# A change to a kernel

A Trainium2 kernel in raw Bass. Each change is traced through the code before it is run; then its result is given, and at the end why.

## The inputs

From the reference program:

~~~python
D_MODEL = 2048
BATCH = 1
SEQ = 256
DEPTH = 1
GRID_W = 64
CTX_LEN = 256
MIX_WIDTH = D_MODEL
ATT_WIDTH = MIX_WIDTH // 2
RWKV_WIDTH = MIX_WIDTH - ATT_WIDTH
ATT_HEAD_DIM = 128
N_Q_HEADS = ATT_WIDTH // ATT_HEAD_DIM
N_KV_HEADS = 2
GQA_GROUP = N_Q_HEADS // N_KV_HEADS
KV_WIDTH = N_KV_HEADS * ATT_HEAD_DIM
WINDOW = 128
BLOCK = 128
ROPE_BASE = 10000.0
RWKV_HEAD_DIM = 64
N_RWKV_HEADS = RWKV_WIDTH // RWKV_HEAD_DIM
LORA_W = 64
LORA_A = 64
LORA_G = 128
N_DIR = 2
ATT_IN = ATT_WIDTH + 2 * KV_WIDTH
RWKV_IN = 3 * RWKV_WIDTH + N_DIR * (LORA_W + LORA_A) + LORA_G
IN_WIDTH = ATT_IN + RWKV_IN
D_FF = 4 * D_MODEL
N_MOD = 6
NORM_EPS = 1e-6
GN_EPS = 64e-5
kernel_name = 'hybrid_swa_rwkv7_diffusion_block'
_drawn_inputs = setup_inputs
def setup_inputs(seed: int = 0) -> dict:
    key = jax.random.key(seed)
    ks = jax.random.split(key, 32)
    L, D, R = DEPTH, D_MODEL, RWKV_WIDTH
    f32 = jnp.float32
    def nrm(k, shape, scale):
        return jax.random.normal(k, shape, f32) * scale
    def gain(k, shape):
        return 1.0 + nrm(k, shape, 0.02)
    return {
        'x': nrm(ks[0], (BATCH, SEQ, D), 1.0),
        'c': nrm(ks[1], (BATCH, D), 1.0),
        'ctx': nrm(ks[2], (BATCH, CTX_LEN, D), 1.0),
        'c_ctx': nrm(ks[3], (D,), 1.0),
        'w_ada': nrm(ks[4], (L, D, N_MOD * D), D ** -0.5),
        'b_ada': nrm(ks[5], (L, N_MOD * D), 0.01),
        'g_pre_mix': gain(ks[6], (L, D)),
        'g_post_mix': gain(ks[7], (L, D)),
        'g_pre_mlp': gain(ks[8], (L, D)),
        'g_post_mlp': gain(ks[9], (L, D)),
        'w_in': nrm(ks[10], (L, D, IN_WIDTH), D ** -0.5),
        'attn_sink': nrm(ks[11], (L, N_Q_HEADS), 0.5),
        'rwkv_mu_prev': jax.random.uniform(ks[12], (L, RWKV_IN), f32, 0.0, 0.5),
        'rwkv_mu_next': jax.random.uniform(ks[13], (L, RWKV_IN), f32, 0.0, 0.5),
        'rwkv_w0': nrm(ks[14], (L, N_DIR, R), 0.5),
        'rwkv_w2': nrm(ks[15], (L, N_DIR, LORA_W, R), 0.5 * LORA_W ** -0.5),
        'rwkv_a0': nrm(ks[16], (L, N_DIR, R), 0.5),
        'rwkv_a2': nrm(ks[17], (L, N_DIR, LORA_A, R), 0.5 * LORA_A ** -0.5),
        'rwkv_g2': nrm(ks[18], (L, LORA_G, R), LORA_G ** -0.5),
        'rwkv_k_k': 0.85 + nrm(ks[19], (L, R), 0.05),
        'rwkv_k_a': 1.0 + nrm(ks[20], (L, R), 0.05),
        'rwkv_r_k': nrm(ks[21], (L, N_RWKV_HEADS, RWKV_HEAD_DIM), 0.1),
        'rwkv_ln_w': gain(ks[22], (L, R)),
        'rwkv_ln_b': nrm(ks[23], (L, R), 0.01),
        'w_out': nrm(ks[24], (L, D, D), D ** -0.5),
        'w_mlp_in': nrm(ks[25], (L, D, D_FF), D ** -0.5),
        'w_mlp_out': nrm(ks[26], (L, D_FF, D), D_FF ** -0.5),
    }
def setup_inputs(seed=0):
    import zlib
    import numpy as np
    out = dict(_drawn_inputs(seed))
    spreads = {}
    factors = {'b_ada': 3.135,
     'g_pre_mix': 3.761,
     'g_post_mix': 4.946,
     'g_pre_mlp': 19.216,
     'g_post_mlp': 60.556,
     'attn_sink': 8.0,
     'rwkv_ln_w': 113.61,
     'rwkv_ln_b': 200.0,
     'rwkv_k_k': 4.992}
    for name, (base, spread) in spreads.items():
        noise = np.random.default_rng([zlib.crc32(name.encode()), seed]).standard_normal(out[name].shape)
        drawn = base * np.exp(spread * noise) if base else spread * noise
        out[name] = jnp.asarray(drawn.astype(out[name].dtype))
    for name, factor in factors.items():
        out[name] = (out[name] * factor).astype(out[name].dtype)
    return out
~~~

## The kernel

This version passes the check below. Parts that the changes do not touch are left out, as marked.

~~~python
from contextlib import ExitStack
import numpy as np
import concourse.bass as bass
from concourse import mybir
F32 = mybir.dt.float32
F32R = mybir.dt.float32r
ALU = mybir.AluOpType
ACT = mybir.ActivationFunctionType
AX = mybir.AxisListType
P = 128
D = 2048
KT = D // P
SEQ, CTX = 256, 256
TOK = CTX + SEQ
NQ, NKV, HD = 8, 2, 128
GQ = NQ // NKV
ATT_IN = NQ * HD + 2 * NKV * HD
N_ADA = 6 * D // P
SLAB = 27
T_R, T_K, T_V, T_W, T_A, T_G = 0, 8, 16, 24, 25, 26
FT = 8
L = 64
NCH = TOK // L
HC = NCH // 2
LEVELS = 5
F_FF = 4 * D // P
SLOT = 2048
# ... lines 28 to 33 left out
V_C, V_CC, V_GMIX, V_GMLP = 0, 16, 32, 48
M_SH1, M_SC1, M_GT1, M_SH2, M_SC2, M_GT2 = (16 * k for k in range(6))
# ... lines 36 to 40 left out
    ident = np.eye(P, dtype=f)
# ... lines 42 to 73 left out
class Chain:
    def __init__(self, eng, sem):
        self.eng, self.sem, self.base, self.n = eng, sem, 0, 0
    def link(self, ins):
        ins.then_inc(self.sem, 1)
        self.n += 1
        self.eng.wait_ge(self.sem, self.base + self.n)
    def enter(self, i, per):
        self.outer, self.per, self.n0 = self.base, per, self.n
        self.base = self.outer + self.n + i * per
        self.n = 0
    def leave(self, turns):
        assert self.n == self.per, (self.n, self.per)
        self.base, self.n = self.outer + self.n0 + turns * self.per, 0
def build_program(nc, x, c, ctx_tok, c_ctx, w_ada, b_ada, g_pre_mix, g_post_mix, g_pre_mlp, g_post_mlp,
# ... lines 89 to 91 left out
    with stack:
        sem = lambda name: stack.enter_context(nc.semaphore(name))
        PS = [stack.enter_context(nc.psum_tensor(f"bank{b}", [P, 512], F32)) for b in range(8)]
        end = [16512]
        def place(name, shape, dtype=F32, offset=None):
            size = 4 * int(np.prod(shape[1:]))
            size = (size + 31) // 32 * 32
            if offset is None:
                offset = end[0]
                end[0] += size
            assert offset + size <= nc.sbuf_usable_end, (name, offset, size)
            return nc.alloc_sbuf_tensor_at(name, shape, dtype, offset=offset)
        class Region:
            def __init__(self, offset, size):
                self.at, self.end = offset, offset + size
            def place(self, name, shape, dtype=F32):
                size = (4 * int(np.prod(shape[1:])) + 31) // 32 * 32
                assert self.at + size <= self.end, (name, self.at, size, self.end)
# ... lines 110 to 115 stand in the diff
            at[0] += n
            return rec[:, at[0] - n:at[0]]
        ident, ones_bd = cols(P), cols(P)
# ... lines 119 to 125 left out
        vec = place("vec", [P, 64])
        bada = place("bada", [P, N_ADA])
        modc = place("modc", [P, N_ADA, 2])
        silc = place("silc", [P, KT, 2])
# ... lines 130 to 138 stand in the diff
        SZ_A, SZ_B = 64 * 1024, 45 * 1024 + 64
        reg_b = reg_a + SZ_A
        reg_c = reg_b + SZ_B
        SZ_C = nc.sbuf_usable_end - reg_c
# ... lines 143 to 147 left out
        s_kv = rb.place("s_kv", [P, 2 * FT, TOK])
        s_w = rb.place("s_w", [P, TOK])
        s_a = rb.place("s_a", [P, TOK])
        s_g = rb.place("s_g", [P, SEQ])
        rc = Region(reg_c, SZ_C)
# ... lines 153 to 160 stand in the diff
        xs = xa.place("xs", [P, 4, D])
        prow = xa.place("prow", [P, 3, P])
# ... lines 163 to 168 stand in the diff
        rot1 = rr.place("rot1", [P, 512])
        rot2 = rr.place("rot2", [P, 512])
        mixt = nc.alloc_sbuf_tensor_at("mixt", [P, KT, SEQ], F32, offset=reg_a)
# ... lines 172 to 204 left out
        U_ = [gc.place(f"U{d}", [P, P]) for d in range(2)]
        P_ = [gh.place(f"P{d}", [P, P]) for d in range(2)]
        yb = gc.place("yb", [P, 2, SEQ])
        pc = gc.place("pc", [P, 10])
# ... lines 209 to 223 stand in the diff
        junk2 = nc.alloc_sbuf_tensor_at("junk2", [P, D], F32, offset=reg_a + 54 * 1024)
        ffo = nc.alloc_sbuf_tensor_at("ffo", [P, 2, D], F32, offset=reg_a)
        junk3 = nc.alloc_sbuf_tensor_at("junk3", [P, D], F32, offset=reg_a + 16 * 1024)
        fin = nc.alloc_sbuf_tensor_at("fin", [P, 2, D], F32, offset=reg_b)
# ... lines 228 to 234 stand in the diff
        ss_done, sq_done, xhat_done = sem("squares_summed"), sem("root_done"), sem("tokens_normed")
        xT_done, hm_done, hh_done, hl_done = sem("tokens_transposed"), sem("modulated"), sem("h_high"), sem("h_low")
        whi_ready, wlo_ready, w_used = sem("weights_high"), sem("weights_low"), sem("weights_used")
        ctx_out, rot_out = sem("context_kv_out"), sem("latent_qkv_out")
# ... lines 239 to 241 left out
        a_qh, a_qT, a_qTo, a_sc, a_lg = sem("q_head_copied"), sem("q_transposed"), sem("qT_out"), sem("scores_done"), sem("negmax_ready")
# ... lines 243 to 258 left out
        d_gp, d_dg, d_gm, d_gt, d_x, d_x1 = sem("gpost_landed"), sem("gate_diag"), sem("gate_rows"), sem("gate_ready"), sem("x_again"), sem("x1_ready")
        d_tr, d_hm, d_hh, d_hl = sem("x1_transposed"), sem("x1_modulated"), sem("h2_high"), sem("h2_low")
        e_re, e_ff = sem("mlp_relu"), sem("mlp_squared")
# ... lines 262 to 265 left out
        pe_go, pool_go = sem("tensor_goes_on"), sem("gpsimd_goes_on")
# ... lines 267 to 270 left out
        STREAMS = [(d, g) for d in range(2) for g in range(2)]
        halves = [slice(L * h, L * h + L) for h in range(2)]
# ... lines 273 to 281 stand in the diff
        w_in2 = w_in[0]
        v_slab = w_in2[:, ATT_IN:].rearrange("(k p) f -> p k f", p=P)
# ... lines 284 to 299 stand in the diff
                sp.dma_start(raw[kt % 2][:, 0:ATT_IN], w_in2[kt * P:(kt + 1) * P, 0:ATT_IN]).then_inc(raw_landed[kt % 2], 16)
            def load_tile(m, i, view, col):
                slot_free(m, i)
                sp.dma_start(raw[m % 2][:, :].rearrange("p (k f) -> p k f", k=KT), view[:, :, bass.ds(col, P)]
                             ).then_inc(raw_landed[m % 2], 16)
# ... lines 305 to 310 left out
            def load_rows(m0, n, w):
                with sp.Fori(0, n // 2) as i:
                    for j in range(2):
                        slot_free(m0 + j, i)
# ... lines 315 to 323 stand in the diff
                sp.dma_start(out[0, t * P:(t + 1) * P, :], fin[:, t, :]).then_inc(o_st, 16)
            sp.wait_ge(o_st, 32)
# ... lines 326 to 331 stand in the diff
                pool.wait_ge(a_qT, h + 1)
                pool.sem_inc(pool_go, 1)
                pool.tensor_copy(qh[:, :, :], qtk[:, :, bass.ds(h * HD, HD)]).then_inc(a_qh, 1)
# ... lines 335 to 360 left out
        def _(act):
# ... lines 362 to 371 left out
            act.dma_start(prow[0:N_ADA, 2, :], b_ada[0].rearrange("(k p) -> k p", p=P)).then_inc(s_rows, 16)
            for t in range(2):
                act.dma_start(xs[:, t, :], ctx_tok[0, t * P:(t + 1) * P, :]).then_inc(s_x, 16)
# ... lines 375 to 381 stand in the diff
            A(stat[:, 0:32], vec[:, 0:32], ACT.Sigmoid).then_inc(silu_sig, 1)
            act.wait_ge(s_x, 64)
            act.wait_ge(silu_done, 1)
            for t in range(4):
                if t:
                    act.wait_ge(ss_done, t)
# ... lines 388 to 406 stand in the diff
            for m in range(KT):
                high(m, 0, ATT_IN)
# ... lines 409 to 411 left out
            act.wait_ge(w_used, KT)
            for t in range(2):
                A(ktk[:, t, :], PS[t][:, 0:256], ACT.Copy).then_inc(ctx_out, 1)
# ... lines 415 to 425 left out
            q0, turns, _ = SLAB_LOOPS[0]
# ... lines 427 to 430 left out
            q0, turns, _ = SLAB_LOOPS[1]
            kv = lambda e: s_kv[:, bass.ds(e, 1), :].rearrange("p a n -> p (a n)")
            with act.Fori(0, turns - 1) as i:
                for j in range(2):
                    base(q0 + j, i, kv(2 * i + j), mu0[:, bass.ds(2 * i + T_K + j, 1)])
# ... lines 436 to 441 stand in the diff
            act.wait_ge(s_sink, 16)
            with act.Fori(0, NQ) as h:
                act.wait_ge(a_qT, h + 2)
                A(qT[:, :, :].rearrange("p a n -> p (a n)"), PS[2][:, 0:256], ACT.Copy, scale=float(HD) ** -0.5).then_inc(a_qTo, 1)
                act.wait_ge(a_lg, h + 1)
                for t in range(2):
                    A(sc[:, t, :], sc[:, t, :], ACT.Exp, bias=ast[:, 2 + t:3 + t], accum_out=ast[:, 4 + t:5 + t]).then_inc(a_ex, 1)
                    A(ast[:, 6 + t:7 + t], sink[:, bass.ds(h, 1)], ACT.Exp, bias=ast[:, 2 + t:3 + t]).then_inc(a_ex, 1)
# ... lines 450 to 457 left out
            with act.Fori(0, FT) as i:
# ... lines 459 to 489 left out
                for n in range(NCH):
# ... lines 491 to 493 left out
                    for d in range(2):
                        if n == NCH - 1:
                            continue
                        last = L if d == 0 else 0
                        ck = chunk(d, n)
                        act.wait_ge(c_s, 2 * (NCH - 1) * i + 2 * n + d + 1)
                        A(S_[d][:, :], PS[3 * d + 2][:, 0:P], ACT.Copy, scale=ep[d][:, ck, last:last + 1]).then_inc(c_so, 1)
                act.wait_ge(r_yc, i + 1)
                A(kd[:, 0:SEQ], yb[:, 0, :], ACT.Square).then_inc(r_sq, 1)
# ... lines 503 to 510 stand in the diff
                A(h2h[:, 4 * t:4 * t + 4, :], mixt[:, 4 * t:4 * t + 4, :], ACT.Copy).then_inc(d_mh, 1)
            with act.Fori(0, KT // 2) as i:
                for j in range(2):
                    high(M_OUT + j, i)
            act.wait_ge(w_used, M_IN)
            for t in range(2):
                for b in range(4):
                    A(mm_[:, t, b * 512:(b + 1) * 512], PS[4 * t + b][:, :], ACT.Copy).then_inc(d_out, 1)
# ... lines 519 to 553 left out
            for t in range(2):
                for b in range(4):
                    A(ffo[:, t, b * 512:(b + 1) * 512], PS[4 * t + b][:, :], ACT.Copy).then_inc(o_out, 1)
# ... lines 557 to 560 left out
            A(stat[:, 30:32], stat[:, 28:30], ACT.Sqrt).then_inc(o_ss, 1)
        @block.vector
# ... lines 563 to 569 stand in the diff
            nc.vector.tensor_copy(vec[:, :], PS[0][:, 128:192]).then_inc(prm_done, 1)
            nc.vector.tensor_copy(bada[:, :], PS[0][:, 192:192 + N_ADA]).then_inc(prm_done, 1)
            dve.wait_ge(prm_done, 3)
            ch.link(STT(out=mu0[:, :], in0=prm[:, P_MUP:P_MUP + SLAB], scalar=-1.0, in1=prm[:, P_MUN:P_MUN + SLAB],
                        op0=ALU.mult, op1=ALU.subtract))
            ch.link(TS(mu0[:, :], mu0[:, :], 1.0, None, ALU.add))
# ... lines 576 to 598 stand in the diff
            for kt in range(KT):
                dve.wait_ge(xT_done, kt + 1)
# ... lines 601 to 604 left out
                TS(hmod[:, kt % 2, CTX:TOK], b[:, CTX:TOK], amod[:, 0, kt:kt + 1], modc[:, M_SH1 + kt, 0:1],
                   ALU.mult, ALU.add).then_inc(hm_done, 1)
                if kt:
                    h_low(kt - 1)
            h_low(KT - 1)
            def low(m, i=0, n=SLOT):
# ... lines 611 to 618 stand in the diff
                cs = rope[:, t, 0, :].unsqueeze(1).to_broadcast([P, nh, HD])
                ch.link(TT(rot1[:, 0:n].rearrange("p (h n) -> p h n", h=nh), src.rearrange("p (h n) -> p h n", h=nh), cs, ALU.mult))
                src4 = src.rearrange("p (h a j n) -> p h a j n", h=nh, a=2, j=2)
# ... lines 622 to 627 left out
            dve.wait_ge(w_used, KT)
            dve.wait_ge(s_attc, 16)
            for t in range(2):
                rotate(ktk[:, 2 + t, :], PS[2 + t][:, 0:256], t, NKV)
                ch.link(nc.vector.tensor_copy(vtk[:, 2 + t, :], PS[2 + t][:, 256:512]))
# ... lines 633 to 641 stand in the diff
                dst = dst.rearrange("p (a n) -> p a n", a=n)
                col = lambda b: prm[:, bass.ds(tile + b, 1)]
                ch.link(STT(out=dst[:, :, 1:SEQ], in0=src[:, :, 0:SEQ - 1], scalar=col(P_MUP), in1=dst[:, :, 1:SEQ],
                            op0=ALU.mult, op1=ALU.add))
                STT(out=dst[:, :, 0:SEQ - 1], in0=src[:, :, 1:SEQ], scalar=col(P_MUN), in1=dst[:, :, 0:SEQ - 1],
                    op0=ALU.mult, op1=ALU.add).then_inc(slab_done, 1)
            flat = lambda t, e: t[:, bass.ds(e, 1), :].rearrange("p a n -> p (a n)")
            for q, (tile, dst) in enumerate(zip(SLAB_ORDER, (s_g, s_w, s_a))):
                shift(q, 0, dst[:, :], tile)
            q0, turns, _ = SLAB_LOOPS[0]
            with dve.Fori(0, turns) as i:
                ch.enter(i, 2)
# ... lines 654 to 668 stand in the diff
                for t in range(2):
                    dve.wait_ge(a_sc, 2 * h + t + 1)
                    ins = TT(sc[:, t, :], PS[3 + t][:, :], amask[:, t, :], ALU.add)
# ... lines 672 to 674 left out
                TS(ast[:, 2:4], ast[:, 12:14], -1.0, None, ALU.mult).then_inc(a_lg, 1)
# ... lines 676 to 686 left out
            with dve.Fori(0, FT) as i:
# ... lines 688 to 768 left out
                TS(kd[:, SEQ:TOK], PS[1][:, 0:SEQ], 1.0 / L, GN_EPS, ALU.mult, ALU.add).then_inc(r_vt, 1)
# ... lines 770 to 773 left out
                ch.link(TT(yb[:, 0, :], yb[:, 0, :], yb[:, 1, :], ALU.add))
                dve.wait_ge(g_gg, i + 1)
                TT(flat(mixt, i + NQ), yb[:, 0, :], gg[:, :], ALU.mult).then_inc(ft_done, 1)
# ... lines 777 to 796 stand in the diff
            dve.wait_ge(d_ss, 2)
            TS(stat[:, 14:16], stat[:, 12:14], 1.0 / D, EPS, ALU.mult, ALU.add).then_inc(d_rt, 1)
# ... lines 799 to 814 left out
            for kt in range(KT):
# ... lines 816 to 818 left out
                TS(hm2[:, kt % 2, :], PS[kt % 4][:, 0:SEQ], amod2[:, kt:kt + 1], modc[:, M_SH2 + kt, 0:1], ALU.mult, ALU.add
                   ).then_inc(d_hm, 1)
                if kt:
# ... lines 822 to 830 stand in the diff
            with dve.Fori(0, F_FF // 2 - 1) as i:
                for j in range(2):
# ... lines 833 to 839 left out
            TS(stat[:, 28:30], stat[:, 26:28], 1.0 / D, EPS, ALU.mult, ALU.add).then_inc(o_rt, 1)
            dve.wait_ge(o_ss, 3)
            ch.link(nc.vector.reciprocal(stat[:, 18:20], stat[:, 30:32]))
            for t in range(2):
                ch.link(STT(out=ffo[:, t, :], in0=ffo[:, t, :], scalar=stat[:, 18 + t:19 + t], in1=gates[:, 1, :],
                            op0=ALU.mult, op1=ALU.mult))
                TT(fin[:, t, :], ffo[:, t, :], x1[:, t, :], ALU.add).then_inc(o_fin, 1)
# ... lines 847 to 854 stand in the diff
            tr(PS[0][:, 0:N_PRM], prow[0:N_PRM, 0, :], ident[0:N_PRM, 0:N_PRM])
            tr(PS[0][:, 128:192], prow[0:64, 1, :], ident[0:64, 0:64])
# ... lines 857 to 877 stand in the diff
                    pe.wait_ge(hm_done, kt - 3)
                for t in range(4):
                    t_ = tr(PS[1 + kt % 4][:, t * P:(t + 1) * P], xs[:, t, kt * P:(kt + 1) * P], ident)
                t_.then_inc(xT_done, 1)
            def parts(hi, lo, s, w):
                return ((hi, whi[s][:, w]), (lo, whi[s][:, w]), (hi, wlo[s][:, w]))
            pe.wait_ge(hl_done, KT)
            for kt in range(KT):
# ... lines 886 to 889 left out
                for bank, t, w in groups:
                    ts = slice(t * P, (t + 1) * P)
                    for n, (a_, b_) in enumerate(parts(hth[:, kt, ts], htl[:, kt, ts], s, w)):
                        last = mm(bank[:, :], a_, b_, start=kt == 0 and n == 0, stop=kt == KT - 1 and n == 2)
                last.then_inc(w_used, 1)
            def slab_tile(q, i, tok):
                m = M_SLAB + q
                s = m % 2
                n = tok.stop - tok.start
                pe.wait_ge(wlo_ready, 2 * i + m + 1)
                if q >= 2:
                    pe.wait_ge(slab_done, 2 * i + q - 1)
                else:
                    pe.wait_ge(ctx_out, 2 * q + 2)
                for kt in range(KT):
                    w = slice(kt * P, (kt + 1) * P)
                    for k, (a_, b_) in enumerate(parts(hth[:, kt, tok], htl[:, kt, tok], s, w)):
                        last = mm(PS[q % 2][:, 0:n], b_, a_, start=kt == 0 and k == 0, stop=kt == KT - 1 and k == 2)
                last.then_inc(w_used, 1)
# ... lines 909 to 918 stand in the diff
                for t in range(4):
                    t_ = tr(PS[g][:, t * P:(t + 1) * P], ktk[:, t, g * HD:(g + 1) * HD], ident)
                t_.then_inc(kT_done, 1)
            pe.wait_ge(kT_out, 2)
            for g in range(NKV):
                with pe.Fori(0, GQ) as hh:
                    h = hh + g * GQ
                    pe.wait_ge(a_qh, h + 1)
                    for t in range(2):
                        t_ = tr(PS[2][:, t * P:(t + 1) * P], qh[:, t, :], ident)
# ... lines 929 to 932 left out
                    for t in range(2):
                        pe.wait_ge(a_pr, 2 * h + t + 1)
                        for k in range(4):
                            t_ = tr(PS[5 + t][:, k * P:(k + 1) * P], sc[:, t, k * P:(k + 1) * P], ident)
                        t_.then_inc(a_pT, 1)
                    pe.wait_ge(a_oo, h + 1)
                    for t in range(2):
                        pe.wait_ge(a_pTo, 2 * h + t + 1)
                        for k in range(4):
                            last = mm(PS[7][:, t * P:(t + 1) * P], vtk[:, k, g * HD:(g + 1) * HD], pT[:, t, k * P:(k + 1) * P],
# ... lines 943 to 947 left out
            with pe.Fori(0, FT) as i:
# ... lines 949 to 1006 left out
                for n in range(NCH):
# ... lines 1008 to 1017 left out
                    for d in range(2):
# ... lines 1019 to 1027 left out
                        if n >= HC:
                            last = mm(y, U_[d][:, :], arb[d][:, ck - HC, :], start=False, stop=True)
                            if n == NCH - 1:
                                last.then_inc(c_y, 1)
                        if n < NCH - 1:
                            mm(PS[3 * d + 2][:, 0:P], bbt[d][:, ck, :], U_[d][:, :], start=False, stop=True).then_inc(c_s, 1)
                pe.wait_ge(r_yb, i + 1)
                mm(PS[0][:, :], ones_bd, yb[:, :, :].rearrange("p a n -> p (a n)"), start=True, stop=True).then_inc(r_mu, 1)
# ... lines 1036 to 1045 stand in the diff
                pe.wait_ge(wlo_ready, m + 1)
                for b in range(8):
                    ts = slice(b // 4 * P, (b // 4 + 1) * P)
                    w = slice(b % 4 * 512, b % 4 * 512 + 512)
                    for n, (a_, b_) in enumerate(parts(h2h[:, kt, ts], h2l[:, kt, ts], s, w)):
                        last = mm(PS[b][:, :], a_, b_, start=kt == 0 and n == 0, stop=kt == KT - 1 and n == 2)
                last.then_inc(w_used, 1)
            pe.wait_ge(d_out, 8)
            pe.wait_ge(d_xh, 2)
            for kt in range(KT):
                if kt >= 4:
                    pe.wait_ge(d_hm, kt - 3)
                for t in range(2):
# ... lines 1059 to 1075 stand in the diff
                pe.wait_ge(f_fl, 2 * i + j + 1)
                pe.wait_ge(wlo_ready, 2 * i + m + 1)
                for b in range(8):
                    ts = slice(b // 4 * P, (b // 4 + 1) * P)
                    w = slice(b % 4 * 512, b % 4 * 512 + 512)
                    for n, (a_, b_) in enumerate(parts(fsh[j][:, ts], fsl[j][:, ts], s, w)):
                        last = mm(PS[b][:, :], a_, b_, start=first and n == 0, stop=final and n == 2)
# ... lines 1083 to 1093 left out
def kernel(**inputs):
# ... lines 1095 to 1101 left out
    for name, a in named:
        a = _np.ascontiguousarray(a)
        arrays[f"in_{name}_dram"] = a
        args.append(nc.dram_tensor(f"in_{name}_dram", a.shape, _mybir.dt.from_np(a.dtype), kind="ExternalInput").ap())
    args.append(nc.dram_tensor("out_0_dram", (1, SEQ, D), F32, kind="ExternalOutput").ap())
# ... lines 1107 to 1109 left out
~~~

## The check

Each version is built for the chip and then run in the instruction-level simulator with its race detector on. The run must end, and the outputs must be finite and agree with the reference within bounds. A version can fail by a data race, a semaphore race, a deadlock, NaN or inf, wrong values, a read of memory that it has not written, or a refusal by the build. The simulator fills memory that was never written with NaN and refuses most reads of bytes that still belong to an earlier tile. The race detector takes semaphore waits and drains, with what follows from them, as order. Queue order serves between TensorE's matmuls and transposes, except in the row-tile case below; on another engine it does not order a compute instruction's write after an earlier compute instruction's read, whatever the distance. It also counts as data races, when nothing orders them, two engines on one PSUM bank and 32-partition quadrant, reads included; two matmuls from different row tiles of one tiling mode into one bank and quadrant; and two Pool instructions in which different Q7 cores both read or both write the same 16 partitions, the cores being counted from each operand's start partition. A wait on an engine's compute instruction covers its earlier compute instructions. Most reads of SBUF or PSUM bytes last written under another tensor's name are refused, padding included.

## Change 1, to the kernel above

~~~diff
--- before.py
+++ after.py
@@ -110,6 +110,7 @@
                 t = nc.alloc_sbuf_tensor_at(name, shape, dtype, offset=self.at)
                 self.at += size
                 return t
+        at_rec = end[0]
         rec = place("rec", [P, rec_const.shape[1]])
         at = [0]
         def cols(n):
@@ -130,9 +131,11 @@
         amod = place("amod", [P, 2, KT])
         amod2 = place("amod2", [P, KT])
         stat = place("stat", [P, 32])
+        onec = place("onec", [P, 1])
         sink = place("sink", [P, NQ])
         raw = [place(f"raw{s}", [P, SLOT]) for s in range(2)]
         ring_hl = end[0]
+        ada = [nc.alloc_sbuf_tensor_at(f"ada{s}", [P, SLOT], F32, offset=ring_hl + s * 4 * SLOT) for s in range(4)]
         whi = [place(f"whi{s}", [P, SLOT], F32R) for s in range(2)]
         wlo = [place(f"wlo{s}", [P, SLOT], F32R) for s in range(2)]
         reg_a = end[0]
@@ -153,8 +156,12 @@
         qtk = rc.place("qtk", [P, 2, NQ * HD])
         ktk = rc.place("ktk", [P, 4, NKV * HD])
         vtk = rc.place("vtk", [P, 4, NKV * HD])
+        at_ktr = rc.at
         ktr = rc.place("ktr", [P, NKV, TOK])
         att_c = rc.place("att_c", [P, 2 * TOK + 2 * 2 * HD])
+        mb = [nc.alloc_sbuf_tensor_at("mb0", [P, 2, 512], F32, offset=at_ktr), rc.place("mb1", [P, 2, 512])]
+        macc = [nc.alloc_sbuf_tensor_at(f"macc{g}", [P, 512], F32, offset=reg_b + 12 * 1024 + g * 2048) for g in range(3)]
+        macc.append(rc.place("macc3", [P, 512]))
         amask = att_c[:, 0:2 * TOK].rearrange("p (a n) -> p a n", a=2)
         rope = att_c[:, 2 * TOK:].rearrange("p (t a n) -> p t a n", t=2, a=2)
         xa = Region(reg_b, SZ_B)
@@ -163,6 +170,8 @@
         xb = Region(reg_a, SZ_A)
         modrow = xb.place("modrow", [2, 4096])
         junk = xb.place("junk", [P, D])
+        aacc = xb.place("aacc", [P, 2, 2, 512])
+        pick = xb.place("pick", [P, 2, 2])
         xc = Region(reg_c, SZ_C)
         hmod = xc.place("hmod", [P, 2, TOK])
         rr = Region(reg_b, SZ_B)
@@ -209,15 +218,18 @@
         wsl = gc.place("wsl", [P, 3, P])
         ffh = nc.alloc_sbuf_tensor_at("ffh", [P, F_FF, SEQ], F32, offset=reg_a)
         mm_ = nc.alloc_sbuf_tensor_at("mm_", [P, 2, D], F32, offset=reg_a + 16 * 1024)
-        gpost = nc.alloc_sbuf_tensor_at("gpost", [P, 2, D], F32, offset=reg_a + 32 * 1024)
+        gpost = nc.alloc_sbuf_tensor_at("gpost", [P, D], F32, offset=reg_a + 32 * 1024)
         diag = nc.alloc_sbuf_tensor_at("diag", [P, 2, P], F32, offset=reg_a + 48 * 1024)
-        ones = nc.alloc_sbuf_tensor_at("ones", [P, P], F32, offset=reg_a + 50 * 1024)
+        masks = Region(at_rec + 2 * P * 4, 4 * (rec_const.shape[1] - 2 * P))
+        eb = [masks.place(f"eb{s}", [P, 2, 512]) for s in range(2)]
+        ones = masks.place("ones", [P, P])
         hm2 = nc.alloc_sbuf_tensor_at("hm2", [P, 2, SEQ], F32, offset=reg_a + 52 * 1024)
         er = Region(reg_b, nc.sbuf_usable_end - reg_b)
         h2h = er.place("h2h", [P, KT, SEQ], F32R)
         h2l = er.place("h2l", [P, KT, SEQ], F32R)
         gates = er.place("gates", [P, 2, D])
         x1 = er.place("x1", [P, 2, D])
+        gpost2 = er.place("gpost2", [P, D])
         relu = er.place("relu", [P, 2, SEQ])
         fsh = [er.place(f"fsh{s}", [P, SEQ], F32R) for s in range(2)]
         fsl = [er.place(f"fsl{s}", [P, SEQ], F32R) for s in range(2)]
@@ -228,7 +240,13 @@
         s_const, s_rows, s_x = sem("constants_landed"), sem("param_rows_landed"), sem("tokens_landed")
         s_attc, s_sink = sem("att_constants_landed"), sem("sink_landed")
         raw_landed = [sem(f"raw{s}_landed") for s in range(2)]
-        ada_used = sem("ada_slot_used")
+        ada_landed = [sem(f"ada{s}_landed") for s in range(4)]
+        ada_used, ada_dve, ada_sum, ada_pick = sem("ada_slot_used"), sem("ada_block_summed"), sem("ada_sums_ready"), sem("pick_ready")
+        mb_landed = [sem(f"mod_blocks{s}_landed") for s in range(2)]
+        m_acc, m_red, m_out = sem("mod_block_added"), sem("mod_partitions_summed"), sem("mod_group_out")
+        eb_landed = [sem(f"gate_blocks{s}_landed") for s in range(2)]
+        e_zero, e_bias, e_acc, e_red, e_gt = (sem("gate_zeroed"), sem("gate_bias_landed"), sem("gate_block_added"),
+                                              sem("gate_partitions_summed"), sem("gate2_ready"))
         prm_T, prm_done = sem("params_transposed"), sem("params_in_columns")
         silu_sig, silu_done = sem("silu_sigmoid"), sem("silu_ready")
         row_out, row_T, mod_done = sem("mod_row_out"), sem("mod_transposed"), sem("mod_in_columns")
@@ -273,9 +291,9 @@
         block = stack.enter_context(nc.Block())
         M_ATT, M_SLAB, M_OUT, M_IN, M_MO = 0, KT, KT + SLAB, 2 * KT + SLAB, 2 * KT + SLAB + F_FF
         M_END = M_MO + F_FF
-        ADA_USES = 3 * KT * 2
+        M_GROUPS, M_EARLY = 12, 3
         def landed(m0, i):
-            return m0 % 2, 16 * (ADA_USES // 2 + m0 // 2 + 1 + i)
+            return m0 % 2, 16 * (m0 // 2 + 1 + i)
         SLAB_ORDER = [T_G, T_W, T_A]
         SLAB_LOOPS = [(3, FT // 2, T_R), (3 + FT, FT, T_K)]
         rk_row = r_k.rearrange("a h n -> a (h n)")
@@ -284,16 +302,14 @@
         v_mlp = w_mlp_in[0].rearrange("(k p) f -> p k f", p=P)
         @block.sync
         def _(sp):
-            with sp.Fori(0, 3) as ps:
-                for kt in range(KT):
-                    for h in range(2):
-                        sp.wait_ge(ada_used, ps * (2 * KT) + (2 * kt + h + 1))
-                        sp.dma_start(raw[h][:, :], w_ada[0, kt * P:(kt + 1) * P, bass.ds(ps * 4096 + h * SLOT, SLOT)]
-                                     ).then_inc(raw_landed[h], 16)
+            with sp.Fori(0, KT // 2) as i:
+                for k in range(4):
+                    sp.wait_ge(ada_used, 4 * i + k + 1)
+                    sp.wait_ge(ada_dve, 4 * i + k + 1)
+                    sp.dma_start(ada[k][:, :], w_ada[0, bass.ds(i * (2 * P) + k // 2 * P, P), k % 2 * SLOT:(k % 2 + 1) * SLOT]
+                                 ).then_inc(ada_landed[k], 16)
             def slot_free(m, i=0):
-                if isinstance(i, int) and m < 2:
-                    sp.wait_ge(ada_used, ADA_USES + 2 - 1 + m)
-                else:
+                if not (isinstance(i, int) and m < 2):
                     sp.wait_ge(wlo_ready, 2 * i + (m - 1))
             for kt in range(KT):
                 slot_free(kt)
@@ -315,9 +331,15 @@
                         sp.dma_start(raw[(m0 + j) % 2][:, :], w[bass.ds(i * (2 * P) + j * P, P), :]
                                      ).then_inc(raw_landed[(m0 + j) % 2], 16)
             load_rows(M_OUT, KT, w_out[0])
-            with sp.Fori(0, F_FF // 2) as i:
-                for j in range(2):
-                    load_tile(M_IN + j, i, v_mlp, i * (2 * P) + j * P)
+            for cb in range(4):
+                with sp.Fori(0, KT // 4) as i:
+                    for j in range(4):
+                        load_tile(M_IN + KT * cb + j, 2 * i, v_mlp, i * (4 * P) + (KT * cb + j) * P)
+                        if j % 2 == 0:
+                            sp.wait_ge(e_acc, 4 * i + (KT * cb + j + 2))
+                            sp.dma_start(eb[j // 2][:, :, :], w_ada[0, bass.ds(i * (4 * P) + j * P, 2 * P), M_GT2 * P + cb * 512:
+                                                                    M_GT2 * P + (cb + 1) * 512]
+                                         .rearrange("(k p) f -> p k f", p=P)).then_inc(eb_landed[j // 2], 16)
             load_rows(M_MO, F_FF, w_mlp_out[0])
             for t in range(2):
                 sp.wait_ge(o_fin, t + 1)
@@ -326,6 +348,20 @@
         @block.gpsimd
         def _(pool):
             ch = Chain(pool, pool_s)
+            def mod_load(g, r, free, col):
+                if free is not None:
+                    pool.wait_ge(m_acc, free)
+                pool.dma_start(mb[r % 2][:, :, :], w_ada[0, 2 * r * P:2 * (r + 1) * P, col].rearrange("(k p) f -> p k f", p=P)
+                               ).then_inc(mb_landed[r % 2], 16)
+            pool.wait_ge(ada_used, 2 * KT + 4)
+            pool.wait_ge(hm_done, 1)
+            for g in range(M_EARLY + 1):
+                for r in range(KT // 2):
+                    q = g * (KT // 2) + r
+                    mod_load(g, r, 2 * (q - 1) if q >= 2 else None, slice(M_GT1 * P + g * 512, M_GT1 * P + (g + 1) * 512))
+            with pool.Fori(0, M_GROUPS - M_EARLY - 1) as i:
+                for r in range(KT // 2):
+                    mod_load(0, r, i * KT + ((M_EARLY + 1) * KT + 2 * (r - 1)), bass.ds(i * 512 + (M_GT1 * P + (M_EARLY + 1) * 512), 512))
             pool.wait_ge(rot_out, 1)
             pool.wait_ge(w_used, M_OUT)
             with pool.Fori(0, NQ) as h:
@@ -375,7 +411,6 @@
             for t in range(2):
                 act.dma_start(xs[:, 2 + t, :], x[0, t * P:(t + 1) * P, :]).then_inc(s_x, 16)
             act.dma_start(sink[:, :], attn_sink.to_broadcast([P, NQ])).then_inc(s_sink, 16)
-            act.sem_inc(row_out, 1)
             act.sem_inc(a_oo, 1)
             act.sem_inc(e_re, 2)
             act.wait_ge(prm_done, 3)
@@ -388,19 +423,21 @@
                 A(junk[:, :], xs[:, t, :], ACT.Square, accum_out=stat[:, t:t + 1]).then_inc(ss_done, 1)
             act.wait_ge(x_var, 1)
             A(stat[:, 8:12], stat[:, 4:8], ACT.Sqrt).then_inc(sq_done, 1)
-            with act.Fori(0, 3) as ps:
-                act.wait_ge(ada_used, ps * (2 * KT) + (2 * KT + 2))
-                act.wait_ge(row_T, ps + 1)
-                for b in range(8):
-                    A(modrow[:, b * 512:(b + 1) * 512], PS[b][0:2, :], ACT.Copy).then_inc(row_out, 1)
+            act.wait_ge(ada_used, 2 * KT + 4)
+            act.wait_ge(ada_sum, 2)
+            for b in range(8):
+                A(modrow[:, b * 512:(b + 1) * 512], PS[b][0:2, :], ACT.Copy).then_inc(row_out, 1)
             for kt in range(KT):
                 act.wait_ge(hm_done, kt + 1)
                 if kt == 0:
-                    act.wait_ge(row_T, 4)
+                    act.wait_ge(row_T, 1)
                 A(hth[:, kt, :], hmod[:, kt % 2, :], ACT.Copy).then_inc(hh_done, 1)
             def high(m, i=0, n=SLOT):
                 s, count = landed(m, i)
                 act.wait_ge(raw_landed[s], count)
+                if isinstance(i, int) and m < 2:
+                    act.wait_ge(ada_used, 2 * KT + 4)
+                    act.wait_ge(ada_dve, 2 * KT + 4)
                 if not (isinstance(i, int) and m < 2):
                     act.wait_ge(w_used, 2 * i + m - 1)
                 A(whi[s][:, 0:n], raw[s][:, 0:n], ACT.Copy).then_inc(whi_ready, 1)
@@ -436,6 +473,7 @@
             for j in range(2):
                 e = 2 * (turns - 1) + j
                 base(q0 + j + 2 * (turns - 1), 0, s_kv[:, e, :], mu0[:, T_K + e:T_K + e + 1], last=j == 1)
+            act.wait_ge(m_acc, M_GROUPS * KT)
             for g in range(NKV):
                 act.wait_ge(kT_done, g + 1)
                 A(ktr[:, g, :], PS[g][:, :], ACT.Copy).then_inc(kT_out, 1)
@@ -503,8 +541,10 @@
                 act.wait_ge(r_vt, i + 1)
                 A(kd[:, 0:SEQ], kd[:, SEQ:TOK], ACT.Sqrt).then_inc(r_sd, 1)
             act.wait_ge(ft_done, FT + 1)
-            for t in range(2):
-                act.dma_start(gpost[:, t, :], (g_post_mix, g_post_mlp)[t].to_broadcast([P, D])).then_inc(d_gp, 16)
+            for t, g_post in ((gpost, g_post_mix), (gpost2, g_post_mlp)):
+                act.dma_start(t[:, :], g_post[0:1, :].to_broadcast([P, D])).then_inc(d_gp, 16)
+            act.wait_ge(e_zero, 1)
+            act.dma_start(gates[0:1, 1, :], b_ada[0:1, M_GT2 * P:6 * D]).then_inc(e_bias, 16)
             for t in range(2):
                 act.dma_start(x1[:, t, :], x[0, t * P:(t + 1) * P, :]).then_inc(d_x, 16)
             for t in range(4):
@@ -563,7 +603,8 @@
         def _(dve):
             ch = Chain(dve, dve_s)
             TT, TS, STT = nc.vector.tensor_tensor, nc.vector.tensor_scalar, nc.vector.scalar_tensor_tensor
-            dve.sem_inc(mod_done, 1)
+            dve.sem_inc(ada_dve, 4)
+            dve.sem_inc(e_acc, 4)
             dve.sem_inc(ft_done, 1)
             dve.wait_ge(prm_T, 1)
             nc.vector.tensor_copy(prm[:, :], PS[0][:, 0:N_PRM]).then_inc(prm_done, 1)
@@ -576,23 +617,41 @@
             dve.wait_ge(silu_sig, 1)
             TT(silc[:, :, :].rearrange("p k j -> p j k"), vec[:, 0:32].rearrange("p (j k) -> p j k", j=2),
                stat[:, 0:32].rearrange("p (j k) -> p j k", j=2), ALU.mult).then_inc(silu_done, 1)
+            ch.link(nc.vector.memset(pick[:, :, :], 0.0))
+            for j in range(2):
+                nc.vector.memset(pick[:, j, j:j + 1], 1.0).then_inc(ada_pick, 1)
+            ch.link(nc.vector.memset(aacc[:, :, :, :], 0.0))
+            dve.wait_ge(silu_done, 1)
+            with dve.Fori(0, KT // 2) as i:
+                ch.enter(i, 4)
+                for k in range(4):
+                    dve.wait_ge(ada_landed[k], 16 * i + 16)
+                    if k >= 2:
+                        dve.wait_ge(ada_dve, 4 * i + (4 + k - 1))
+                    else:
+                        dve.wait_ge(ada_dve, 4 * i + (4 + k - 1))
+                    for j in range(2):
+                        ins = STT(out=aacc[:, k % 2, j, :], in0=ada[k][:, 3 * 512:SLOT], scalar=silc[:, bass.ds(2 * i + k // 2, 1), j],
+                                  in1=aacc[:, k % 2, j, :], op0=ALU.mult, op1=ALU.add)
+                        if j == 0:
+                            ch.link(ins)
+                        else:
+                            ins.then_inc(ada_dve, 1)
+            ch.leave(KT // 2)
             dve.wait_ge(ss_done, 4)
             TS(stat[:, 4:8], stat[:, 0:4], 1.0 / D, EPS, ALU.mult, ALU.add).then_inc(x_var, 1)
             dve.wait_ge(sq_done, 1)
             ch.link(nc.vector.reciprocal(stat[:, 12:16], stat[:, 8:12]))
             for t in range(4):
                 TS(xs[:, t, :], xs[:, t, :], stat[:, 12 + t:13 + t], None, ALU.mult).then_inc(xhat_done, 1)
-            with dve.Fori(0, 3) as ps:
-                dve.wait_ge(row_T, ps + 2)
-                for j in range(2):
-                    TT(modc[:, bass.ds(ps * 32, 32), j], PS[0][:, j:64:2], bada[:, bass.ds(ps * 32, 32)],
-                       ALU.add).then_inc(mod_done, 1)
-            dve.wait_ge(mod_done, 7)
+            dve.wait_ge(row_T, 1)
+            for j in range(2):
+                TT(modc[:, 0:2 * KT, j], PS[0][:, j:64:2], bada[:, 0:2 * KT], ALU.add).then_inc(mod_done, 1)
+            dve.wait_ge(mod_done, 2)
+            ch.link(nc.vector.memset(onec[:, :], 1.0))
             for j in range(2):
                 ch.link(STT(out=amod[:, j, :], in0=modc[:, M_SC1:M_SC1 + KT, j], scalar=1.0, in1=vec[:, V_GMIX:V_GMIX + KT],
                             op0=ALU.add, op1=ALU.mult))
-            ch.link(STT(out=amod2[:, :], in0=modc[:, M_SC2:M_SC2 + KT, 0], scalar=1.0, in1=vec[:, V_GMLP:V_GMLP + KT],
-                        op0=ALU.add, op1=ALU.mult))
             def h_low(kt):
                 dve.wait_ge(hh_done, kt + 1)
                 TT(htl[:, kt, :], hmod[:, kt % 2, :], hth[:, kt, :].bitcast(F32), ALU.subtract).then_inc(hl_done, 1)
@@ -611,8 +670,23 @@
                 s = m % 2
                 dve.wait_ge(whi_ready, 2 * i + m + 1)
                 TT(wlo[s][:, 0:n], raw[s][:, 0:n], whi[s][:, 0:n].bitcast(F32), ALU.subtract).then_inc(wlo_ready, 1)
+            def mod_step(g, i, k):
+                if k % 2 == 0:
+                    dve.wait_ge(mb_landed[k // 2 % 2], 16 * (KT // 4) * i + 16 * (KT // 4 * g + k // 4 + 1))
+                acc = macc[g] if g < M_EARLY else macc[M_EARLY]
+                src, s_c = mb[k // 2 % 2][:, k % 2, :], silc[:, k, 0:1]
+                if k == 0:
+                    TS(acc[:, :], src, s_c, None, ALU.mult).then_inc(m_acc, 1)
+                else:
+                    dve.wait_ge(m_acc, KT * i + (KT * g + k))
+                    STT(out=acc[:, :], in0=src, scalar=s_c, in1=acc[:, :], op0=ALU.mult, op1=ALU.add).then_inc(m_acc, 1)
+            def mod_out(i, n, at, reds):
+                dve.wait_ge(m_red, i + reds)
+                TT(modc[:, bass.ds(4 * i + at, n), 0], PS[2][:, 0:n], bada[:, bass.ds(4 * i + at, n)], ALU.add).then_inc(m_out, 1)
             for m in range(KT):
                 low(m, 0, ATT_IN)
+                for k in range(4):
+                    mod_step(m // 4, 0, 4 * (m % 4) + k)
             low(M_SLAB)
             def rotate(dst, src, t, nh):
                 n = nh * HD
@@ -633,9 +707,10 @@
                 for q in range(2):
                     rotate(qtk[:, t, q * 512:(q + 1) * 512], PS[4 + 2 * t + q][:, :], t, 4)
             dve.sem_inc(rot_out, 1)
-            def shift(q, i, dst, tile, last=False):
+            def shift(q, i, dst, tile, last=False, between=lambda: None):
                 if not last:
                     low(M_SLAB + q + 1, i)
+                between()
                 dve.wait_ge(slab_base, 2 * i + q + 1)
                 n = dst.free_size() // SEQ if dst.free_size() > SEQ else 1
                 src = PS[q % 2][:, 0:n * SEQ].rearrange("p (a n) -> p a n", a=n)
@@ -654,15 +729,26 @@
                 for j in range(2):
                     shift(q0 + j, i, flat(s_r, 2 * i + j), 2 * i + T_R + j)
             ch.leave(turns)
+            mod_out(0, 4 * M_EARLY, M_GT1, 1)
             q0, turns, _ = SLAB_LOOPS[1]
+            assert turns == M_GROUPS - M_EARLY - 1
+            def mods(i, j):
+                if j == 0:
+                    mod_out(i, 4, M_GT1 + 4 * M_EARLY, 2)
+                for k in range(KT // 2):
+                    mod_step(M_EARLY + 1, i, KT // 2 * j + k)
             with dve.Fori(0, turns - 1) as i:
                 ch.enter(i, 2)
                 for j in range(2):
-                    shift(q0 + j, i, flat(s_kv, 2 * i + j), 2 * i + T_K + j)
+                    shift(q0 + j, i, flat(s_kv, 2 * i + j), 2 * i + T_K + j, between=lambda: mods(i, j))
             ch.leave(turns - 1)
             for j in range(2):
                 e = 2 * (turns - 1) + j
-                shift(q0 + e, 0, s_kv[:, e, :], T_K + e, last=j == 1)
+                shift(q0 + e, 0, s_kv[:, e, :], T_K + e, last=j == 1, between=lambda: mods(turns - 1, j))
+            mod_out(turns, 4, M_GT1 + 4 * M_EARLY, 2)
+            dve.wait_ge(m_out, turns + 2)
+            ch.link(STT(out=amod2[:, :], in0=modc[:, M_SC2:M_SC2 + KT, 0], scalar=1.0, in1=vec[:, V_GMLP:V_GMLP + KT],
+                        op0=ALU.add, op1=ALU.mult))
             dve.wait_ge(s_sink, 16)
             with dve.Fori(0, NQ) as h:
                 ch.enter(h, 4)
@@ -777,20 +863,20 @@
             ch.leave(FT)
             dve.wait_ge(ft_done, FT + 1)
             ch.link(nc.vector.memset(ones[:, :], 1.0))
+            nc.vector.memset(gates[:, 1, :], 0.0).then_inc(e_zero, 1)
             for t in range(4):
                 dve.wait_ge(d_mh, t + 1)
                 TT(h2l[:, 4 * t:4 * t + 4, :], mixt[:, 4 * t:4 * t + 4, :], h2h[:, 4 * t:4 * t + 4, :].bitcast(F32),
                    ALU.subtract).then_inc(d_ml, 1)
-            for n in range(2 * KT):
+            for n in range(KT):
                 if n >= 2:
                     dve.wait_ge(d_gm, n - 1)
-                col = (M_GT1 if n < KT else M_GT2) + n % KT
-                TS(diag[:, n % 2, :], ident, modc[:, col, 0:1], None, ALU.mult).then_inc(d_dg, 1)
+                TS(diag[:, n % 2, :], ident, modc[:, M_GT1 + n, 0:1], None, ALU.mult).then_inc(d_dg, 1)
             dve.wait_ge(d_gp, 32)
-            dve.wait_ge(d_gm, 2 * KT)
-            for b in range(8):
-                part = slice(b % 4 * 512, b % 4 * 512 + 512)
-                TT(gates[:, b // 4, part], PS[b][:, :], gpost[:, b // 4, part], ALU.mult).then_inc(d_gt, 1)
+            dve.wait_ge(d_gm, KT)
+            for b in range(4):
+                part = slice(b * 512, b * 512 + 512)
+                TT(gates[:, 0, part], PS[b][:, :], gpost[:, part], ALU.mult).then_inc(d_gt, 1)
             with dve.Fori(0, KT // 2) as i:
                 for j in range(2):
                     low(M_OUT + j, i)
@@ -822,9 +908,24 @@
                     h2_low(kt - 1)
             h2_low(KT - 1)
             low(M_IN)
-            with dve.Fori(0, F_FF // 2) as i:
-                for j in range(2):
-                    low(M_IN + j + 1, i)
+            def gate_out(cb):
+                dve.wait_ge(e_red, cb + 1)
+                part = slice(cb * 512, (cb + 1) * 512)
+                TT(gates[:, 1, part], PS[2 + cb][:, :], gpost2[:, part], ALU.mult).then_inc(e_gt, 1)
+            dve.wait_ge(e_bias, 16)
+            for cb in range(4):
+                with dve.Fori(0, KT // 4) as i:
+                    for j in range(4):
+                        low(M_IN + KT * cb + j + 1, 2 * i)
+                        if j % 2 == 0:
+                            dve.wait_ge(eb_landed[j // 2], 16 * i + 16 * (4 * cb + 1))
+                        dve.wait_ge(e_acc, 4 * i + (KT * cb + j + 4))
+                        acc = gates[:, 1, cb * 512:(cb + 1) * 512]
+                        STT(out=acc, in0=eb[j // 2][:, j % 2, :], scalar=silc[:, bass.ds(4 * i + j, 1), 0], in1=acc,
+                            op0=ALU.mult, op1=ALU.add).then_inc(e_acc, 1)
+                if cb:
+                    gate_out(cb - 1)
+            gate_out(3)
             def hidden_low(i, j):
                 dve.wait_ge(f_fh, 2 * i + j + 1)
                 TT(fsl[j][:, :], flat(ffh, 2 * i + j), fsh[j][:, :].bitcast(F32), ALU.subtract).then_inc(f_fl, 1)
@@ -847,8 +948,7 @@
         @block.tensor
         def _(pe):
             mm, tr = nc.tensor.matmul, nc.tensor.transpose
-            pe.sem_inc(ada_used, 2)
-            pe.sem_inc(row_T, 1)
+            pe.sem_inc(ada_used, 4)
             pe.sem_inc(a_qT, 1)
             pe.wait_ge(s_const, 16)
             pe.wait_ge(s_rows, 16 * 14)
@@ -857,21 +957,25 @@
             tr(PS[0][:, 192:192 + N_ADA], prow[0:N_ADA, 2, :], ident[0:N_ADA, 0:N_ADA]).then_inc(prm_T, 1)
             pe.wait_ge(silu_done, 1)
             pe.wait_ge(prm_done, 3)
-            with pe.Fori(0, 3) as ps:
-                pe.wait_ge(row_out, 8 * ps + 1)
-                pe.wait_ge(mod_done, 2 * ps + 1)
-                for kt in range(KT):
-                    for h in range(2):
-                        pe.wait_ge(raw_landed[h], ps * (16 * KT) + 16 * (kt + 1))
-                        for b in range(4):
-                            last = mm(PS[4 * h + b][0:2, :], silc[:, kt, :], raw[h][:, b * 512:(b + 1) * 512],
-                                      start=kt == 0, stop=kt == KT - 1)
-                        last.then_inc(ada_used, 1)
-                pe.wait_ge(row_out, 8 * ps + 9)
-                pe.sem_inc(pe_go, 1)
-                for k in range(32):
-                    t_ = tr(PS[0][:, 2 * k:2 * k + 2], modrow[:, k * P:(k + 1) * P], ident[0:2, 0:2])
-                t_.then_inc(row_T, 1)
+            def ada_rows(i, slots, first=False, final=False):
+                for k in slots:
+                    pe.wait_ge(ada_landed[k], 16 * i + 16)
+                    for b in range(3):
+                        last = mm(PS[4 * (k % 2) + b][0:2, :], silc[:, 2 * i + k // 2, :], ada[k][:, b * 512:(b + 1) * 512], start=first and k < 2, stop=final and k >= 2)
+                    last.then_inc(ada_used, 1)
+            for i in range(KT // 2):
+                ada_rows(i, range(4), first=i == 0, final=i == KT // 2 - 1)
+            pe.wait_ge(ada_pick, 2)
+            pe.wait_ge(ada_dve, 2 * KT + 4)
+            for h in range(2):
+                for j in range(2):
+                    last = mm(PS[4 * h + 3][0:2, :], pick[:, j, :], aacc[:, h, j, :], start=j == 0, stop=j == 1)
+                last.then_inc(ada_sum, 1)
+            pe.wait_ge(row_out, 8)
+            pe.sem_inc(pe_go, 1)
+            for k in range(32):
+                t_ = tr(PS[0][:, 2 * k:2 * k + 2], modrow[:, k * P:(k + 1) * P], ident[0:2, 0:2])
+            t_.then_inc(row_T, 1)
             pe.wait_ge(xhat_done, 4)
             for kt in range(KT):
                 if kt >= 4:
@@ -909,10 +1013,29 @@
             lat, both = slice(CTX, TOK), slice(0, TOK)
             for q, tok in enumerate((lat, both, both)):
                 slab_tile(q, 0, tok)
-            for (q0, turns, _), tok in zip(SLAB_LOOPS, (lat, both)):
-                with pe.Fori(0, turns) as i:
-                    for j in range(2):
-                        slab_tile(q0 + j, i, tok)
+            q0, turns, _ = SLAB_LOOPS[0]
+            with pe.Fori(0, turns) as i:
+                for j in range(2):
+                    slab_tile(q0 + j, i, lat)
+            def mod_sum(acc, k0):
+                for k in range(4):
+                    last = mm(PS[2][:, k0 + k:k0 + k + 1], acc[:, k * P:(k + 1) * P], onec[:, :], start=True, stop=True)
+                return last
+            pe.wait_ge(rot_out, 1)
+            pe.wait_ge(m_acc, KT * (M_EARLY + 1))
+            for g in range(M_EARLY):
+                last = mod_sum(macc[g], 4 * g)
+            last.then_inc(m_red, 1)
+            q0, turns, _ = SLAB_LOOPS[1]
+            with pe.Fori(0, turns) as i:
+                pe.wait_ge(m_acc, KT * i + KT * (M_EARLY + 1))
+                pe.wait_ge(m_out, i + 1)
+                mod_sum(macc[M_EARLY], 0).then_inc(m_red, 1)
+                for j in range(2):
+                    slab_tile(q0 + j, i, both)
+            pe.wait_ge(m_acc, KT * M_GROUPS)
+            pe.wait_ge(m_out, turns + 1)
+            mod_sum(macc[M_EARLY], 0).then_inc(m_red, 1)
             pe.wait_ge(rot_out, 1)
             pe.wait_ge(slab_done, SLAB)
             for g in range(NKV):
@@ -1036,10 +1159,10 @@
                 pe.wait_ge(r_sq, i + 1)
                 mm(PS[1][:, 0:SEQ], ones_bd, kd[:, 0:SEQ], start=True, stop=True).then_inc(r_var, 1)
             pe.wait_ge(d_ml, 4)
-            for n in range(2 * KT):
+            for n in range(KT):
                 pe.wait_ge(d_dg, n + 1)
                 mm(PS[n // 4][:, n % 4 * P:(n % 4 + 1) * P], ones[:, :], diag[:, n % 2, :], start=True, stop=True).then_inc(d_gm, 1)
-            pe.wait_ge(d_gt, 8)
+            pe.wait_ge(d_gt, 4)
             for kt in range(KT):
                 m = M_OUT + kt
                 s = m % 2
@@ -1059,17 +1182,21 @@
                     t_ = tr(PS[kt % 4][:, t * P:(t + 1) * P], mm_[:, t, kt * P:(kt + 1) * P], ident)
                 t_.then_inc(d_tr, 1)
             pe.wait_ge(d_hl, KT)
-            with pe.Fori(0, F_FF // 2) as i:
-                for j in range(2):
-                    m = M_IN + j
-                    s = m % 2
-                    pe.wait_ge(wlo_ready, 2 * i + m + 1)
-                    pe.wait_ge(e_re, 2 * i + j + 1)
-                    for kt in range(KT):
-                        for k, (a_, b_) in enumerate(parts(h2h[:, kt, :], h2l[:, kt, :], s, slice(kt * P, (kt + 1) * P))):
-                            last = mm(PS[j][:, 0:SEQ], b_, a_, start=kt == 0 and k == 0, stop=kt == KT - 1 and k == 2)
-                    last.then_inc(w_used, 1)
+            for cb in range(4):
+                with pe.Fori(0, KT // 2) as i:
+                    for j in range(2):
+                        m = M_IN + KT * cb + j
+                        s = m % 2
+                        pe.wait_ge(wlo_ready, 2 * i + m + 1)
+                        pe.wait_ge(e_re, 2 * i + (KT * cb + j + 1))
+                        for kt in range(KT):
+                            for k, (a_, b_) in enumerate(parts(h2h[:, kt, :], h2l[:, kt, :], s, slice(kt * P, (kt + 1) * P))):
+                                last = mm(PS[j][:, 0:SEQ], b_, a_, start=kt == 0 and k == 0, stop=kt == KT - 1 and k == 2)
+                        last.then_inc(w_used, 1)
+                pe.wait_ge(e_acc, KT * (cb + 1) + 4)
+                mm(PS[2 + cb][:, :], ones[:, :], gates[:, 1, cb * 512:(cb + 1) * 512], start=True, stop=True).then_inc(e_red, 1)
             pe.wait_ge(e_re, F_FF + 2)
+            pe.wait_ge(e_gt, 4)
             def mlp_out(i, j, first=False, final=False):
                 m = M_MO + j
                 s = m % 2
~~~

### Trace

1. The diff, in order.
 - Buffers: `onec`; `ada[0..3]` over `whi`/`wlo`; `mb0` over `ktr`; `mb1` and `macc3` in `rc`; `macc0..2` in region B; `aacc` and `pick` in region A; `eb` and `ones` over the mask columns of `rec`; `gpost` split in two.
 - Semaphores: `ada_*`, `mb_landed`, `m_acc`/`m_red`/`m_out`, `eb_landed`, `e_*`. `landed` no longer counts the old ada uses.
 - SP: a four-slot ada stream over columns 0 to 4095, and gate blocks inside the MLP weight loads.
 - Pool: modulation block loads.
 - ACT: one modrow pass, extra waits in `high`, a wait on `m_acc`, the bias DMA into `gates`.
 - DVE: `aacc` sums, `mod_step`, `mod_out`, `gate_out`.
 - PE: `ada_rows`, pick matmuls, `mod_sum` into `PS[2]`, gate sums into `PS[2+cb]`.

2. Ada ring. PE starts `ada_used` at 4 and DVE starts `ada_dve` at 4. SP's wait for slot k in trip i is `4 * i + k + 1` on both. At i=0 it passes. At i=1, k=0 it needs 5, the first use of slot 0. At i=7, k=3 it needs 32, the use in trip 6. The final value is 36, which `high` awaits for m<2 before it writes `whi` over `ada`. `wlo` follows through `whi_ready`. Each `ada_landed[k]` has one DMA in flight. This closes.

3. Does `aacc` accumulate in order? k=2 waits 4i+5, so k=0 of the trip is done. k=3 waits 4i+6. k=0 waits 4i+3, which is k=2 of the trip before. Both j halves are covered, since j=0 is linked. Four links per trip match `ch.enter(i, 4)`. The pick matmul puts column sum j in row j of banks 3 and 7. PE waits `ada_dve` 36 and `ada_pick` 2 for it. ACT waits `ada_used` 36 and `ada_sum` 2 before it reads the eight banks, and PE waits `row_out` 8 before it rewrites bank 0. `row_T` 1 then holds ACT's `hth` writes over `modrow` and `aacc`. All ordered.

4. `raw` counts: 16*(m0//2+1+i) fits, since nothing else now lands in `raw`. The first two loads need no wait, because `raw` has no earlier user.

5. Modulation blocks. 12 groups of 512 columns run from 4096 to 10239, which is GT1, SH2 and SC2. Pool's load q waits `m_acc` 2(q-1). For q=2 that is 2, both steps of load 0. In the loop the wait is 16i+64+2(r-1), the same formula. DVE's `mb_landed` count for group g and k is 16*(4g+k//4+1), matching four loads per slot and group. `mb0` and `ktr` are both 4096 bytes, and ACT waits `m_acc` 192 before it writes `ktr`.

6. `macc0..2` lie at region B + 12 to 18 KiB, over `xs` rows. DVE has passed `xT_done` 16 before the first `mod_step`, so the transposes have read `xs`. The later users of those bytes include `s_kv`; its offset depends on a left-out line. PE reads `macc0..2` before its second slab loop, and the `s_kv` base copies follow that loop's matmuls. The wait on those covers the earlier reads.

7. `macc3` reuse. DVE's k=0 write of group 4+i comes after `mod_out`'s wait for `m_red` i+2. PE raises `m_red` to 1 for groups 0 to 2, then to i+2 at the top of turn i, after `m_acc` 16i+64. At i=0 this is group 3; at i=7 it is group 10; the final `mod_sum` is group 11 at `m_acc` 192 and brings `m_red` to 10. No cycle appears: turn i's sum needs only DVE work of turn i-1, whose `low` needs slab tiles that PE has already issued.

8. `PS[2]` between PE and DVE. Slab tiles use banks 0 and 1, so bank 2 is free for the sums. The first sum waits `rot_out`. Turn i waits `m_out` i+1 before it overwrites the bank: at i=0 that is the 12-column read, at i=7 eight reads. The final sum waits `pe.wait_ge(m_out, turns + 1)`, which is 9 = 1+8 reads. DVE's tenth read is `mod_out(turns, 4, M_GT1 + 4 * M_EARLY, 2)`, `TT(modc[...], PS[2][:, 0:n], ...)`, gated by `m_red` 10. It raises `m_out` to 10, awaited by DVE alone with `dve.wait_ge(m_out, turns + 2)`.

9. Who next writes bank 2, and does anything hold it behind that tenth read? It is `tr(PS[2][:, t * P:(t + 1) * P], qh[:, t, :], ident)` in attention, h=0. PE's waits before it:
 - `rot_out` 1: early.
 - `slab_done` 27: raised by the last `shift`, which DVE issues before `mod_out(turns, ...)`, so it does not cover it.
 - `kT_out` 2: from ACT, whose own waits there are `m_acc` 192 and `kT_done`. `m_acc` 192 comes from the last `mod_step`, before the read.
 - `a_qh` 1: from Pool, whose waits are `ada_used` 36, `hm_done` 1, its loads' `m_acc`, `rot_out` 1, `w_used` M_OUT and `a_qT` 1 (PE's initial increment). None of these follows the read.
 The line counts show no hidden line between these waits and the transpose. DVE's read of bank 2 and PE's write of bank 2, on all four quadrants, are therefore unordered. The PSUM page of the Trainium skill says the hardware does not arbitrate two engines on one bank and quadrant, and that the bank must be guarded by semaphore.

10. Could timing hide it? The eight K transposes and two ACT copies lie between the final sum and the transpose, so the read is likely to have ended in practice. A detector that takes only waits and drains, with what follows from them, as order between engines still sees the pair without a path.

11. Gate phase. `eb` slot waits `e_acc` s+2 for step s, so steps s-4 and s-3 are done. `eb_landed` 16i+16(4cb+1) fits four loads per slot and block. DVE waits s+4 for the accumulator. PE waits 16(cb+1)+4, all of the block. `gate_out` waits `e_red`; `mlp_out` waits `e_gt` 4. The zeroing precedes the bias DMA through `e_zero`, and `e_bias` precedes the first add. The first `eb` DMA waits on weights at M_IN, far past the last mask use. Whether the masks give the needed 8704 bytes, and the total in region C, rest on left-out lines.

12. Weighing. Counts, slots, values and progress agree everywhere else. The one open pair is the last `mod_out` read of `PS[2]` against the first query transpose: PE awaits 9 of 10 `m_out`. It is unordered on every schedule, so the forecast is a data race on a PSUM bank.

Verdict before the run: it fails with a data race (chance of passing: 8 in 100).

### Result

The version failed with a data race.

~~~text
PsumBankConflict: PSUM bank conflict (core 0): PE WRITE(bank2) and the earlier DVE READ(bank2) both use PSUM bank 2, partitions 0-31, and nothing orders them: the earlier instruction is DVE instruction #458 and engine PE is only synchronized with DVE instructions through #457.
Prior Instruction I-2492 : DVE TensorTensor wait:S[mod_partitions_summed]>=10 out=[dt.float32@modc_54_set+152:[[192, 128], [2, 4]]] in=[dt.float32@bank2_set:[[512, 128], [1, 4]], dt.float32@bada_53_set+76:[[96, 128], [1, 4]]] op=AluOpType.add  update:S[mod_group_out]++1
Current Instruction I-4604 :  PE Matmult wait:S[q_head_copied]>=R[PE_tmp_4601] out=[dt.float32@bank2_set:[[512, 128], [1, 128]]] in=[dt.float32@rec_49_set:[[3200, 128], [1, 128]], dt.float32@qh_99_set:[[256, 128], [1, 128]]] start_tensor_calc=True stop_tensor_calc=True is_transpose=True tile_size=(128, 128) tile_position=(0, 0) 
~~~

## Trying a fix

Steps 8 and 9 of the trace already found this fault. DVE instruction #458, waiting mod_partitions_summed >= 10, is mod_out(turns, ...) reading PS[2]; I-4604, the PE transpose into bank2, is ordered only through #457 by m_out 9. The repair is to make PE await the tenth `m_out` before attention.

~~~diff
--- before.py
+++ after.py
@@ -1037,4 +1037,5 @@
             pe.wait_ge(m_out, turns + 1)
             mod_sum(macc[M_EARLY], 0).then_inc(m_red, 1)
+            pe.wait_ge(m_out, turns + 2)
             pe.wait_ge(rot_out, 1)
             pe.wait_ge(slab_done, SLAB)
~~~

m_out counts one early read, eight in or beside the second slab loop and the final one: ten, which is turns + 2. The tenth needs only m_red 10, raised before the new wait, so no cycle appears. Every later write of bank 2 then follows the read. No space changes. The remaining risk is a fault hidden in the gate phase, where gates is zeroed and ones is placed over mask columns whose last readers stand partly in left-out lines. Chance of passing: 83 in 100.

The patched version passed the check.

The pass confirms that the tenth `m_out` supplied the missing order; the patched version was not run on a chip. The patch cures the fault. The cause credits #457 to `m_out` 9 wrongly: the last `shift`, issued after that ninth read, raises `slab_done` and directly precedes #458. The patch also holds the K transposes in banks 0 and 1; a wait after `pe.wait_ge(kT_out, 2)` would leave them free.

## Why change 1 failed

The deciding rule is in the check, and the PSUM page of the Trainium skill has it too: two engines on one bank and quadrant need a semaphore. On a chip an overlap raises `PSUM_COLLISION` and can return wrong data. Before the change, `rot_out` covered the rotations' reads of bank 2, and no modulation sum used that bank after them.

The trace in hindsight. Steps 8 and 9 decided it, and they hold: PE awaits nine reads of ten, and no other wait before the query transpose follows the tenth.

Step 6 rested on a left-out line for the offset of `s_kv`. Step 11 left the mask space open. The message's `rec` stride of 3200 settles it: 4 * (3200 - 256) is 11776 bytes, above the 8704 needed. The region C total fits, since the build finished. The patched version's pass supports the remaining counts under this checker. Step 10's remark on timing was not tested.

To carry over. When a PSUM bank is lent to a new producer and reader, count the reader's final increment against the last wait on the writing engine, and check that some wait, direct or through another engine, orders the bank's next user after that last read and not only after the one before it.
